# A change to a kernel

A Trainium2 kernel in raw Bass. Each change is traced through the code before it is run; then its result is given, and at the end why.

## The inputs

From the reference program:

~~~python
D_MODEL = 1024
BATCH = 1
SEQ = 128
DEPTH = 1
DEC_BATCH = 1
DEC_SEQ = 256
PAST_LEN = 128
GRID_W = 64
HY_WIDTH = D_MODEL // 4
RG_WIDTH = D_MODEL // 4
HG_WIDTH = D_MODEL // 4
RET_WIDTH = D_MODEL - HY_WIDTH - RG_WIDTH - HG_WIDTH
HY_ORDER = 2
HY_SHORT = 3
HY_EMB = 33
HY_BANDS = (HY_EMB - 1) // 2
HY_FFN = 64
HY_DECAY_TARGET = 1e-2
HY_DECAY_SHORT = 0.3
HY_DECAY_LONG = 1.5
RG_HEADS = 8
RG_HEAD_DIM = RG_WIDTH // RG_HEADS
RG_CONV = 4
RG_C = 8.0
HG_HEADS = 4
HG_DK = HG_WIDTH // HG_HEADS
HG_DV = HG_WIDTH // HG_HEADS
HG_CHUNK = 32
RET_HEADS = 4
RET_DH = RET_WIDTH // RET_HEADS
RET_CHUNK = 64
ROPE_BASE = 10000.0
N_EXPERTS = 16
N_GROUPS = 4
E_PER_GROUP = N_EXPERTS // N_GROUPS
TOP_K = 2
D_EXPERT = 512
N_MOD = 6
EPS = 1e-6
PROJ_SPLITS = ((HY_ORDER + 1) * HY_WIDTH, RG_WIDTH, RG_WIDTH,
               HG_WIDTH, HG_WIDTH, HG_WIDTH, HG_WIDTH, HG_WIDTH,
               RET_WIDTH, RET_WIDTH, RET_WIDTH, RET_WIDTH)
PROJ_WIDTH = sum(PROJ_SPLITS)
~~~

The reference program's inputs, by name, type and shape:

~~~text
x_prompt: float32 [1, 128, 1024]
x_sample: float32 [1, 256, 1024]
state_rglru: float32 [1, 1, 2, 256]
state_hgrn: float32 [1, 1, 2, 4, 64, 64]
state_ret: float32 [1, 1, 2, 4, 64, 64]
c: float32 [1, 1024]
c_ctx: float32 [1024]
norm1: float32 [1, 1024]
norm2: float32 [1, 1024]
norm_final: float32 [1024]
w_ada: float32 [1, 1024, 6144]
b_ada: float32 [1, 6144]
w_in: float32 [1, 1024, 3584]
w_out: float32 [1, 1024, 1024]
hy_conv_w: float32 [1, 3, 768]
hy_conv_b: float32 [1, 768]
hy_w1: float32 [1, 33, 64]
hy_b1: float32 [1, 64]
hy_w2: float32 [1, 64, 64]
hy_b2: float32 [1, 64]
hy_w3: float32 [1, 64, 1024]
hy_d: float32 [1, 2, 256]
rg_conv_w: float32 [1, 4, 256]
rg_conv_b: float32 [1, 256]
rg_wa: float32 [1, 2, 8, 32, 32]
rg_ba: float32 [1, 2, 256]
rg_wx: float32 [1, 2, 8, 32, 32]
rg_bx: float32 [1, 2, 256]
rg_lambda: float32 [1, 2, 256]
hg_lb: float32 [1, 2, 256]
hg_norm: float32 [1, 256]
ret_decay: float32 [1, 2, 4]
w_router: float32 [1024, 16]
router_bias: float32 [16]
w_gate: float32 [1, 16, 1024, 512]
w_up: float32 [1, 16, 1024, 512]
w_down: float32 [1, 16, 512, 1024]
~~~

## The kernel

This version passes the check below. Parts that the changes do not touch are left out, as marked.

~~~python
import math
from contextlib import ExitStack
import numpy as np
import concourse.bass as bass
from concourse import mybir
ALU = mybir.AluOpType
ACT = mybir.ActivationFunctionType
AX = mybir.AxisListType
F32 = mybir.dt.float32
I32 = mybir.dt.int32
U8 = mybir.dt.uint8
F16 = mybir.dt.float16
P = 128
D = 1024
KT = D // P
CTX, LAT = 128, 256
TOK = CTX + LAT
NT = TOK // P
NMOD = 6
CW = 512
ADA_CHUNKS = NMOD * D // CW
E, FE, NG = 16, 512, 4
ROWS = 96
PACK = CW - P
SMALL, NBIG, HALF = 64, 4, 256
OVBASE = NBIG * ROWS + (E - NBIG) * SMALL
OVER = 2 * TOK // (SMALL + 1)
EPS = 1e-6
# ... lines 29 to 98 left out
    half = (p % DH) // 2
# ... lines 100 to 133 left out
def backbone_step(nc, cols, A, O):
# ... lines 135 to 141 left out
    with ctx:
        def sem(name):
            return ctx.enter_context(nc.semaphore(name))
        def alloc(stack, name, shape, dt=F32):
            return stack.enter_context(nc.sbuf_tensor(name, shape, dt))
# ... lines 147 to 152 left out
        XS = sb("XS", [P, 8 * PADW])
# ... lines 154 to 168 left out
        stat = sb("stat", [P, 4, 16])
# ... lines 170 to 179 left out
        ident = C("ident")
# ... lines 181 to 183 left out
        x_in = XS[:, 0:NT * D].rearrange("p (j d) -> p j d", j=NT)
# ... lines 185 to 192 left out
        HX = mb("HX", [P, 2, 2 * TOK])
# ... lines 194 to 255 left out
        slot += [eb(f"slot{i}", [P, KT, CW]) for i in range(NS, 2 * NS)]
        xe = [eb(f"xe{i}", [P, D]) for i in range(2)]
        xeTa = eb("xeTa", [P, 2, KT, ROWS])
        xeT = [xeTa[:, i] for i in range(2)]
        he = eb("he", [P, 2, FE])
        heT = eb("heT", [P, 3, P])
        ye = [eb(f"ye{i}", [P, D]) for i in range(2)]
        GX = eb("GX", [P, 4, CW])
        G2 = GX[:, :, :].rearrange("p (c h) n -> p c (h n)", c=2)
        gw = eb("gw", [P, NT, 2])
        lst = eb("lst", [P, NT * E], I32)
        rows = eb("rows", [P, NT, 2], I32)
        further_passes = eb("further_passes", [1, 1 + OVER], I32)
        OV = eb("OV", [P, 12, E])
        hTf = hT[:, :, :].rearrange("p k n -> p (k n)")
        g1f = G1[:, :, :].rearrange("p c n -> p (c n)")
        spent = cols["dft_ctx"][0]
        assert cols["mask_b"][0] + P - spent >= (KT - 1) * CW
        third_gate = [const[:, spent + k * CW:spent + k * CW + CW] for k in range(KT - 1)] + [GX[:, 0, :]]
        third_up = [GX[:, k, :] for k in range(1, 4)] + [g1f[:, k * CW:k * CW + CW] for k in range(4)] + \
                   [hTf[:, 2 * CW:3 * CW]]
# ... lines 277 to 283 left out
        PT = hTf[:, 0:2 * E * E].rearrange("p (i n e) -> p i n e", i=2, n=E)
        perm = eb("perm", [1, E], I32)
        SEL1 = hTf[:, 0:NT * P].rearrange("p (j n) -> p j n", j=NT)
        ONE = hTf[:, CW:CW + NT * ROWS].rearrange("p (j n) -> p j n", j=NT)
        OT = hTf[:, CW:CW + 2 * OVER * E].rearrange("p (i n e) -> p i n e", i=2, n=OVER)
# ... lines 289 to 295 left out
        SELW = eb("SELW", [P, D])
        third_down = [[hTf[:, 3 * CW:4 * CW], hTf[:, 4 * CW:5 * CW]], [badarf[:, 0:CW], badarf[:, CW:2 * CW]],
                      [SELW[:, 0:CW], SELW[:, CW:2 * CW]], [hTf[:, 5 * CW:6 * CW], badarf[:, 2 * CW:3 * CW]]]
        tri16 = eb("tri16", [P, 2, P], F16)
        hot = eb("hot", [P, NT, E], F16)
        h2tok = [xe[0], xe[1], ye[0]]
        YG = [[hTf[:, j * D:j * D + D] for j in range(NT)], [SELW[:, :], xe[0][:, :], xe[1][:, :]]]
        SO = hTf[:, 0:2 * NT * P].rearrange("p (i n) -> p i n", i=2 * NT)
        OX = hTf[:, 0:KT * ROWS].rearrange("p (k n) -> p k n", k=KT)
        yps = [y[:, 0:2 * HALF].rearrange("p (h c) -> p h c", h=2) for y in ye]
        xeTs = [xeTa[:, i].rearrange("p k n -> p (k n)")[:, 0:KT * SMALL].rearrange("p (k n) -> p k n", n=SMALL)
                for i in range(2)]
        yp = [y[:, 0:2 * PACK].rearrange("p (h c) -> p h c", h=2) for y in ye]
        LGT = he[:, 0, 0:TOK]
        DIAG = he[:, 1, 0:TOK].rearrange("p (j n) -> p j n", j=NT)
        spread_over = const[:, cols["dft_ctx"][0]:cols["dft_ctx"][0] + 2 * D]
# ... lines 312 to 320 stand in the diff
        moe.close()
        XR = x_in
        psum = ctx.enter_context(nc.psum_tensor("psum", [P, 8, 512], F32))
        filled = [sem(f"filled{b}") for b in range(8)]
        emptied = [sem(f"emptied{b}") for b in range(8)]
        loaded = [sem(f"loaded{i}") for i in range(2 * NS)]
        s = {name: sem(name) for name in (
# ... lines 328 to 330 left out
            "fin_out", "fin_ready", "fin_sq", "norm_var", "norm_rstd", "frs_sqrt", "frs_eps", "fs_ready", "fsq_ready",
            "fu_arg", "fu_sin", "g_silu", "gate_done", "gelu_arg", "gelu_t", "h2_out",
            "h_ready", "hg_abs", "hg_qk", "hg_texp", "hg_tx", "ho_ready", "ht_filled", "ht_ready", "hy_done", "late_in", "wr_in", "lev_arg", "lev_exp",
            "lev_ready", "hg_wexp", "ho_gate", "ro_gate", "gelu", "sp_ready", "logits_exp", "mod1", "n2_ready", "n2_sq", "nf_in", "pads",
            "pool_step", "qd", "res_in", "rg_a", "rg_b", "rg_b2", "rgo", "ro_ready",
# ... lines 336 to 342 stand in the diff
            return not isinstance(n, int) or n >= NBIG
        def by_pairs(n):
            return isinstance(n, int) and NBIG <= n < E - 1 and of_set(n) < 2
        def width(n):
            return HALF if small(n) else PACK
        norms = ("x", "ho", "ro", "n2", "fin")
        uses = {}
        def claim(eng, key):
# ... lines 351 to 354 left out
            return psum[:, n % 8, :]
        def fill(ins, key):
            ins.then_inc(filled[uses[key] % 8], 1)
        def take(eng, key):
            n = uses[key]
            eng.wait_ge(filled[n % 8], n // 8 + 1)
            return psum[:, n % 8, :]
# ... lines 362 to 370 left out
        def further(eng):
            eng.wait_ge(s["route2"], 1)
            return eng.value_load(further_passes[0:1, 0:1], min_val=0, max_val=OVER)
        def tile(j):
            return slice(j * P, j * P + P)
# ... lines 376 to 393 left out
        for half in range(2):
            ret_loads.append((SC16[half * 64:half * 64 + 64, 12:16].rearrange("p (d t) -> p d t", d=2),
                              A["ret_decay"].rearrange("b d (t h) -> h b d t", h=2)[half].to_broadcast([64, 2, 2])))
        @block.tensor
        def _(pe):
            mm = nc.tensor.matmul
            tr = nc.tensor.transpose
# ... lines 401 to 448 left out
            pe.wait_ge(s["xn_ready"], 1)
# ... lines 450 to 506 left out
            def level(lev):
                pe.wait_ge(s["lev_ready"], lev + 1)
                qa, ka = (QB, KB) if lev < NLEV - 1 else (HQ, KB)
                first = [claim(pe, ("lev", lev, par)) for par in range(2)]
                third = [claim(pe, ("lev2", lev, par)) for par in range(2)]
                for b in (2, 0, 1):
                    for t in range(2):
                        a = t * TOK + b * P
                        for par in range(2):
                            o, c = (third, t) if b == 2 else (first, 2 * b + t)
                            rp = slice(par * 64, par * 64 + 64)
                            last = mm(o[par][:, tile(c)], ka[rp, a:a + P], qa[rp, a:a + P], start=True, stop=True,
                                      tile_position=(64 * par, 0))
# ... lines 520 to 559 left out
            for j in range(NT):
                o = claim(pe, ("ho", j))
                first = True
# ... lines 563 to 565 left out
                if j > 0:
                    for d in range(2):
                        w = (j - 1) if d == 0 else (2 - j)
                        for t in range(2):
                            mm(o[:, t * P:t * P + P], (W, LF)[d][:, d, t * TOK + j * P:t * TOK + j * P + P],
                               HGS[:, w, d, t, :], start=first, stop=False, skip_group_check=True)
                            first = False
                for t in range(2):
                    for par in range(2):
# ... lines 575 to 577 left out
                        first = False
# ... lines 579 to 581 left out
            def turn(name, src, ready, count):
# ... lines 583 to 589 left out
            pe.wait_ge(s["xc_ready"], 1)
# ... lines 591 to 682 left out
            for j in range(NT):
                o = claim(pe, ("ro", j))
                first = True
# ... lines 686 to 690 left out
                if j > 0:
                    for d in range(2):
                        for t in range(2):
                            mm(o[:, tile(t)], QD[:, d, t, (j - 1) * P:j * P], RS[:, d, t, :],
                               start=first, stop=False, skip_group_check=True)
                            first = False
                for h in range(4):
                    c = slice(h * 64, h * 64 + 64)
                    if j == 0:
                        last = mm(o[:, c], WC[:, h % 2, h // 2, :], TMR[:, 0, c], start=first, stop=True,
                                  skip_group_check=True)
                        first = False
                    else:
                        for st in range(2):
                            a = st * LAT + (j - 1) * P
                            last = mm(o[:, c], WL[:, h, a:a + P], TMR[:, 1 + st, c], start=False, stop=(st == 1),
                                      skip_group_check=True)
# ... lines 708 to 740 left out
            pe.wait_ge(s["wr_pad"], 1)
# ... lines 742 to 758 left out
            def keep_busy(key, count):
                o = claim(pe, key)
                for i in range(count):
                    last = mm(o[:, 0:TOK], ident, XR[:, i, 0:TOK], start=True, stop=True)
# ... lines 763 to 778 left out
            pe.wait_ge(s["sel"], 1)
            for half in range(2):
                o = claim(pe, ("first", half))
                for kt in range(KT // 2):
                    c = kt * ROWS
                    for j in range(NT):
                        last = mm(o[:, c:c + ROWS], h2tok[j][:, tile(half * 4 + kt)], ONE[:, j, :], start=(j == 0),
                                  stop=(j == NT - 1), skip_group_check=True)
                fill(last, ("first", half))
                if half == 0:
                    o = claim(pe, "lst2")
                    pe.wait_ge(s["sel"], 2)
# ... lines 791 to 794 left out
            held = [uses[("first", half)] % 8 for half in range(2)]
# ... lines 796 to 798 left out
            def later_lists(j):
                pe.wait_ge(s["sel"], j + 3)
                for e in range(2, E):
                    last = mm(psum[:, 7, e:e + 1], SEL[:, e, :], tokid16[:, j:j + 1], start=(j == 0 and e == 2),
                              stop=(j == NT - 1), skip_group_check=True)
                last.then_inc(s["sel_used"], 1)
            def packed(bank, x, w, terms, between=()):
                for k in range(terms):
                    if k in between:
                        later_lists(between.index(k) + 1)
                    for g in range(3):
                        mm(psum[32 * g:32 * g + 32, bank, 0:PACK], x(k, g), w(k)[:, 0:PACK], start=(k == 0),
                           stop=(k == terms - 1), tile_position=(0, 32 * g))
                    for g in range(3):
                        last = mm(psum[96:128, bank, tile(g)], x(k, g), w(k)[:, PACK:CW], start=(k == 0 and g == 0),
                                  stop=(k == terms - 1), skip_group_check=True, tile_position=(0, 96))
                return last
# ... lines 816 to 824 stand in the diff
                    for kt in range(KT // 2):
                        last = tr(psum[:, 0, tile(kt)], src[:, tile(kt)], ident)
                    return last
                for kt in range(KT):
                    c = kt % 4 * ROWS
                    last = tr(psum[:, kt // 4, c:c + ROWS], src[0:ROWS, tile(kt)], ident[0:ROWS, 0:ROWS])
                return last
            def turn_h(p, n=0):
                for q in range(2 if small(n) else 3):
                    c = slice(q, HALF, 2) if by_pairs(n) else tile(q)
                    last = tr(psum[:, 4, tile(q)], he[:, p, c], ident)
                return last
# ... lines 837 to 849 stand in the diff
                return [t[:, k, :] for k in range(KT)]
            def halves_of(t):
                return [[t[:, 2 * q + half, :] for half in range(2)] for q in range(FE // P)]
            def load_x(n):
# ... lines 854 to 862 left out
                return halves_of(slot[home(p, k)]) if k == 2 else rows_of(slot[home(p, k)])
            def gate(n):
                if not (isinstance(n, int) and n == 0):
                    pe.wait_ge(s["xt_ready"], n)
# ... lines 867 to 872 stand in the diff
                    mm(psum[:, 7, 32:32 + E - NBIG], C("twice"), OV[:, 10, NBIG:E], start=True, stop=True,
                       skip_group_check=True).then_inc(s["sel_used"], 1)
                if n > 0:
                    pe.wait_ge(s["h_ready"], n)
                up(p, 3, w, n).then_inc(s["up_done"], 1)
                if n == 12:
                    spread_rows(0)
# ... lines 880 to 893 stand in the diff
                turn_h(p, n).then_inc(s["ht_filled"], 1)
# ... lines 895 to 909 stand in the diff
                if n > 0:
                    pe.wait_ge(s["ya"], n)
                    pe.wait_ge(s["yb"], n)
                down(0, w, n)
                down(1, w, n).then_inc(s["down_done"], 1)
            def down_by_pieces():
                w = weights(E - 1, 2)
                for k in range(FE // P):
                    if k > 0:
                        name, count = (("third_gate", 32), ("third_up", 48), ("third_down", 80))[k - 1]
                        pe.wait_ge(s[name], count * (use(11) + 1) + 16)
                    for half in range(2):
# ... lines 922 to 933 stand in the diff
                for g in range(4):
                    n, r = (P, 32 * g + c) if i < 4 else (32, 4 * h + g)
# ... lines 936 to 953 stand in the diff
            gate(0)
# ... lines 955 to 961 stand in the diff
                pe.wait_ge(s["yb"], 12)
                for o in range(OVER):
                    pe.wait_ge(s["o_sel"], o + 1)
                    if o > 0:
                        pe.wait_ge(s["o_lst"], o)
                    for i in range(2 * NT):
                        last = mm(psum[:, 7, 0:1], SO[:, i, :], C("tokid")[:, i % NT:i % NT + 1],
                                  start=(i == 0), stop=(i == 2 * NT - 1))
                    last.then_inc(s["o_selm"], 1)
                with pe.Fori(0, OVER) as o:
# ... lines 972 to 978 left out
                    turn_h(1).then_inc(s["o_ht"], 1)
                    pe.wait_ge(s["o_htr"], o + 1)
                    down(0, third_down)
# ... lines 982 to 1000 stand in the diff
                count[0] += 1
                ins.then_inc(s[name], 1)
                eng.wait_ge(s[name], count[0])
            return link
        @block.sync
        def _(sp):
# ... lines 1007 to 1011 left out
            def load_pre(i):
# ... lines 1013 to 1016 left out
                sp.dma_start(slot[i % NS][:, :, :], src_of[kind][:, n * CW:n * CW + CW].rearrange(split, p=P)
                             ).then_inc(loaded[i % NS], 16)
            for i in range(len(PRE) - 1):
                load_pre(i)
                if i == 1:
                    sp.dma_start(x_in[:, 0, :], A["x_prompt"][0]).then_inc(s["x_in"], 16)
                    sp.dma_start(x_in[:, 1:3, :], A["x_sample"][0].rearrange("(j p) d -> p j d", p=P)
                                 ).then_inc(s["x_in"], 16)
# ... lines 1025 to 1030 left out
            def load_expert(e, p, k, it, signal=None, n=0):
# ... lines 1032 to 1034 left out
                if k == 2:
# ... lines 1036 to 1039 left out
                    else:
                        dst = flat.rearrange("p (k d) -> p k d", d=D)
# ... lines 1042 to 1045 left out
                sp.dma_start(dst, src).then_inc(loaded[home(p, k)] if signal is None else signal, 16)
# ... lines 1047 to 1050 left out
            def pieces(t, a, n):
                return t[:, a * CW:(a + n) * CW].rearrange("p (k n) -> p k n", n=CW)
            def third_gate_a(e, signal=s["third_gate"]):
                sp.dma_start(pieces(const[:, spent:spent + (KT - 1) * CW], 0, KT - 1), source(e, 0)[:, 0:KT - 1, :]
                             ).then_inc(signal, 16)
            def third_gate_b(e, signal=s["third_gate"]):
                sp.dma_start(GX[:, 0:1, :], source(e, 0)[:, KT - 1:KT, :]).then_inc(signal, 16)
            def third_up_a(e, signal=s["third_up"]):
                sp.dma_start(GX[:, 1:4, :], source(e, 1)[:, 0:3, :]).then_inc(signal, 16)
            def third_up_b(e, signal=s["third_up"]):
                sp.dma_start(pieces(g1f, 0, 4), source(e, 1)[:, 3:7, :]).then_inc(signal, 16)
            def third_up_c(e, signal=s["third_up"]):
                sp.dma_start(pieces(hTf, 2, 1), source(e, 1)[:, 7:8, :]).then_inc(signal, 16)
            def third_down_a(e, signal=s["third_down"]):
                sp.dma_start(hTf[:, 3 * CW:5 * CW], source(e, 2)[:, 0, :]).then_inc(signal, 16)
                sp.dma_start(hTf[:, 5 * CW:6 * CW], source(e, 2)[:, 3, 0:CW]).then_inc(signal, 16)
            def third_down_b(e, signal=s["third_down"]):
                sp.dma_start(badarf[:, 0:2 * CW], source(e, 2)[:, 1, :]).then_inc(signal, 16)
                sp.dma_start(badarf[:, 2 * CW:3 * CW], source(e, 2)[:, 3, CW:D]).then_inc(signal, 16)
            def third_down_c(e, signal=s["third_down"]):
                sp.dma_start(SELW[:, :], source(e, 2)[:, 2, :]).then_inc(signal, 16)
# ... lines 1072 to 1087 left out
            sp.wait_ge(s["x1"], NT)
# ... lines 1089 to 1097 left out
            sp.wait_ge(s["sel_used"], NT)
# ... lines 1099 to 1141 left out
        def _(pool):
# ... lines 1143 to 1149 left out
            def rstd(kind, dst, src):
                pool.wait_ge(s["norm_var"], norms.index(kind) + 1)
# ... lines 1152 to 1163 left out
            pool.dma_start(A["y_rows"][OVBASE - 2 * SMALL:OVBASE, :], T[0:2 * SMALL, 6192:6192 + D]).then_inc(s["y_zero"], 16)
# ... lines 1165 to 1199 left out
            pool.dma_start(G1[:, :, :], A["gate_rows"][0:1].to_broadcast([P, 2, D])).then_inc(s["g1_in"], 16)
            for j in range(NT):
                take(pool, ("ro", j))
            pool.dma_start(XR[:, 0, :], A["x_prompt"][0]).then_inc(s["res_in"], 16)
            pool.dma_start(XR[:, 1:3, :], A["x_sample"][0].rearrange("(j p) d -> p j d", p=P)).then_inc(s["res_in"], 16)
            pool.dma_start(VR[0:KT, :], A["norm_final"].rearrange("(r n) -> r n", n=P)).then_inc(s["nf_in"], 16)
            rstd("ro", stat[:, 3, 0:12], stat[:, 2, 0:12])
            for j in range(NT):
                pool.wait_ge(s["norm_var"], norms.index("n2") + 1 + j)
                g.tensor_tensor(stat[:, 1, j:j + 1], stat[:, 0, j:j + 1], mhalf[:, 0:1], ALU.pow).then_inc(s["norm_rstd"], 1)
# ... lines 1210 to 1224 left out
            for n in range(1, E):
# ... lines 1226 to 1228 left out
                elif n == 2:
                    pool.wait_ge(s["lists"], 1)
                elif n == NBIG:
                    pool.wait_ge(s["lists"], 2)
# ... lines 1233 to 1237 left out
                if small(n):
                    to, of, by = xe[n % 2][:, 0:CW], A["h2_rows"].rearrange("t (h c) -> (t h) c", h=2), lst[:, n:n + 1]
                else:
                    to, of, by = xe[n % 2][0:ROWS, :], A["h2_rows"], lst[0:ROWS, n:n + 1]
# ... lines 1242 to 1251 left out
            for j in range(NT):
                pool.wait_ge(s["norm_var"], norms.index("fin") + NT + j)
                g.tensor_tensor(stat[:, 1, j:j + 1], stat[:, 0, j:j + 1], mhalf[:, 0:1], ALU.pow).then_inc(s["norm_rstd"], 1)
        @block.scalar
        def _(act):
# ... lines 1257 to 1289 left out
            act.wait_ge(s["x_in"], 32)
            for j in range(NT):
                last = a(junk[:, j * D:j * D + D], x_in[:, j, :], ACT.Square, accum_out=stat[:, 2, j:j + 1])
            last.then_inc(s["x_sq"], 1)
# ... lines 1294 to 1460 left out
            for j in range(NT):
                o = take(act, ("ro", j))
                a(RO[:, j, :], o[:, 0:HYC], ACT.Copy)
                give(a(RO2[:, j, :], o[:, 0:HYC], ACT.Square), ("ro", j))
# ... lines 1465 to 1468 left out
            for j in range(NT):
                act.wait_ge(s["x1"], j + 1)
                a(h2tok[j][:, :], XR[:, j, :], ACT.Square, accum_out=stat[:, 2, j:j + 1]).then_inc(s["n2_sq"], 1)
# ... lines 1472 to 1486 left out
                    by_k = h2tok[j][:, :].rearrange("p (k m) -> p k m", k=KT)
                    give(a(by_k[:, :, half * 64:half * 64 + 64], o[:, :].rearrange("p (m k) -> p k m", k=KT), ACT.Copy
                           ), ("h2", j, half))
# ... lines 1490 to 1498 stand in the diff
                act.dma_start(rows.rearrange("r (h c) -> r h c", h=2)[:, :, 0:PACK], yp[p][0:ROWS, :, :]
                              ).then_inc(signal, 16)
                act.dma_start(rows.rearrange("(g r) (h c) -> r h g c", g=3, h=2)[:, :, :, PACK:CW],
                              yp[p][ROWS:P, :, :].rearrange("r h (g c) -> r h g c", g=3)).then_inc(signal, 16)
            def xt_out(n, p, reused):
# ... lines 1504 to 1506 left out
                if small(n):
                    a(xeTs[p].rearrange("p k n -> p (k n)"), psum[:, 0, :], ACT.Copy).then_inc(s["xt_ready"], 1)
                else:
                    a(xeTa[:, p].rearrange("p (b k) n -> p b (k n)", b=2), psum[:, 0:2, 0:KT // 2 * ROWS], ACT.Copy
                      ).then_inc(s["xt_ready"], 1)
            def gate_silu(n, p, reused):
# ... lines 1513 to 1515 left out
                a(he[:, p, 0:width(n)], psum[:, 2, 0:width(n)], ACT.Silu).then_inc(s["g_silu"], 1)
            def spread_out(i):
                act.wait_ge(s["spread"], i + 1)
                to = G2[:, i // 2, i % 2 * CW:i % 2 * CW + CW] if i < 4 else NF[:, i % 2 * CW:i % 2 * CW + CW]
                a(to, psum[:, (1, 7)[i % 2], :], ACT.Copy).then_inc(s["g2_out"], 1)
            def experts(it, first, last_pair):
                for p in range(2):
                    n = 2 * it + p
                    if n == 12:
                        spread_out(0)
                        spread_out(1)
                    if n + 1 < E:
                        gate_silu(n + 1, 1 - p, not (first and p == 0))
                    if not last_pair:
                        xt_out(n + 2, p, True)
                    if n in (12, 13):
                        spread_out(2 * n - 22)
                        spread_out(2 * n - 21)
                    if n >= E - 2:
                        break
                    act.wait_ge(s["down_done"], n + 1)
                    if not first:
                        act.wait_ge(s[f"y_out{p}"], 32 * it)
                    a((yps if small(n) else yp)[p][:, 0, :], psum[:, 5, 0:width(n)], ACT.Copy).then_inc(s["ya"], 1)
                    act.wait_ge(s["ya"], n + 1)
                    act.wait_ge(s["yb"], n + 1)
                    if small(n):
                        write_small(n, p, s[f"y_out{p}"])
                    else:
                        write_rows(n * ROWS, p, s[f"y_out{p}"])
            for half in range(2):
                o = take(act, ("first", half))
                give(a(xeTa[:, 0, half * 4:half * 4 + 4, :].rearrange("p k n -> p (k n)"), o[:, 0:4 * ROWS], ACT.Copy
                       ), ("first", half))
            xt_out(1, 1, False)
            gate_silu(0, 0, False)
            experts(0, True, False)
            experts(1, False, False)
            for it in range(2, 6):
                experts(it, False, False)
            with act.If(further(act) > 0):
                with act.Fori(0, OVER) as o:
                    act.wait_ge(s["o_xt"], o + 1)
                    a(OX.rearrange("p (b k) n -> p b (k n)", b=2), psum[:, 0:2, 0:KT // 2 * ROWS], ACT.Copy
                      ).then_inc(s["o_xtr"], 1)
                    act.wait_ge(s["o_up"], o + 1)
                    a(he[:, 1, 0:PACK], psum[:, 2, 0:PACK], ACT.Silu).then_inc(s["o_silu"], 1)
                    act.wait_ge(s["o_y"], o + 1)
                    write_rows(o * ROWS + OVBASE, 1, s["o_out"])
                    act.wait_ge(s["o_out"], 32 * o + 32)
            experts(6, False, False)
            experts(7, False, True)
# ... lines 1568 to 1576 stand in the diff
                act.dma_start(dst, XR[:, j, :]).then_inc(s["fin_out"], 16)
            act.wait_ge(s["fin_out"], 16 * NT)
        @block.vector
        def _(dve):
            link = steps(dve, "dve_step")
            v = nc.vector
            v.memset(wr[:, KT * E:], 0.0).then_inc(s["wr_pad"], 1)
# ... lines 1584 to 1628 left out
            dve.wait_ge(s["x_sq"], 1)
            v.tensor_scalar(stat[:, 0, 0:NT], stat[:, 2, 0:NT], 1.0 / D, EPS, ALU.mult, ALU.add).then_inc(s["norm_var"], 1)
# ... lines 1631 to 1633 left out
            last.then_inc(s["xn_ready"], 1)
# ... lines 1635 to 1653 left out
            v.tensor_scalar(FRS, FRS, EPS, None, ALU.add).then_inc(s["frs_eps"], 1)
# ... lines 1655 to 1713 left out
            def level_args(lev):
                h = LEVELS[lev]
                for d in range(2):
                    x0, x1, x = halves(HX[:, d, :], h)
# ... lines 1718 to 1720 left out
                    v.tensor_tensor(e1, x1, ref, ALU.subtract).then_inc(s["lev_arg"], 1)
# ... lines 1722 to 1790 left out
            conv(lambda t: XC[:, t, :], lambda t: CU[:, 6 + t, :], 4, 2, lambda k, t: col("rcw", 2 * k + t),
                 lambda t: col("rcb", t), range(2)).then_inc(s["xc_ready"], 1)
# ... lines 1793 to 1824 left out
            def head_norm(name, x, x2, gate, meanwhile):
# ... lines 1826 to 1832 left out
                dve.wait_ge(s["norm_rstd"], norms.index(name) + 1)
# ... lines 1834 to 1967 left out
            def norm2_diag(j):
                dve.wait_ge(s["norm_rstd"], norms.index("n2") + 1 + j)
                v.tensor_scalar(DIAG[:, j, :], ident, stat[:, 1, j:j + 1], None, ALU.mult).then_inc(s["n2_ready"], 1)
# ... lines 1971 to 1983 left out
            residual(0, 1).then_inc(s["x1"], 1)
            residual(1, 0)
            norm2_var(0)
            residual(1, 1).then_inc(s["x1"], 1)
# ... lines 1988 to 1991 left out
            residual(2, 1).then_inc(s["x1"], 1)
# ... lines 1993 to 2003 left out
            dve.wait_ge(s["norm_rstd"], norms.index("n2") + NT)
# ... lines 2005 to 2048 left out
            cnt, more, upto, base, shift, key, pos, first, cap = (OV[:, i, :] for i in (0, 1, 2, 3, 4, 5, 6, 8, 9))
# ... lines 2050 to 2054 left out
            v.tensor_tensor(ONE, C("count")[:, 0:ROWS].unsqueeze(1).to_broadcast([P, NT, ROWS]),
                            R[10][:, :, 0:1].to_broadcast([P, NT, ROWS]), ALU.is_equal).then_inc(s["sel"], 1)
            v.tensor_tensor(SEL1, C("count")[:, 0:P].unsqueeze(1).to_broadcast([P, NT, P]),
                            R[10][:, :, 1:2].to_broadcast([P, NT, P]), ALU.is_equal).then_inc(s["sel"], 1)
            modrow_out(11)
            def selection(j):
                if j > 0:
                    dve.wait_ge(s["sel_used"], j)
                v.tensor_tensor(SEL[:, 2:E, :], C("count")[:, 0:P].unsqueeze(1).to_broadcast([P, E - 2, P]),
                                R[10][:, j, 2:E].unsqueeze(2).to_broadcast([P, E - 2, P]), ALU.is_equal).then_inc(s["sel"], 1)
# ... lines 2065 to 2077 left out
            v.tensor_scalar(cap, pos, float(NBIG), float(ROWS - SMALL), ALU.is_lt, ALU.mult)
            link(v.tensor_scalar(first, pos, float(NBIG), float(ROWS - SMALL), ALU.min, ALU.mult))
            v.tensor_scalar(cap, cap, float(SMALL), None, ALU.add)
            link(v.scalar_tensor_tensor(first, pos, float(SMALL), first, ALU.mult, ALU.add))
            link(v.tensor_tensor(shift, cnt, cap, ALU.subtract))
            link(v.tensor_scalar(more, shift, 0.0, None, ALU.is_gt))
            for m in range(1, (TOK - SMALL - 1) // ROWS + 1):
                link(v.scalar_tensor_tensor(more, shift, float(m * ROWS), more, ALU.is_gt, ALU.add))
            selection(1)
            link(v.tensor_tensor_scan(upto, C("ones")[:, 0:E], more, 0.0, ALU.mult, ALU.add))
            link(v.tensor_tensor(base, upto, more, ALU.subtract))
            link(v.tensor_scalar(shift, base, float(ROWS), float(OVBASE), ALU.mult, ALU.add))
            link(v.tensor_tensor(shift, shift, cap, ALU.subtract))
            link(v.tensor_tensor(shift, shift, first, ALU.subtract))
# ... lines 2092 to 2094 left out
            link(v.tensor_tensor(R[8], R[8], first.unsqueeze(1).to_broadcast([P, NT, E]), ALU.add))
            selection(2)
            for k in range(2):
                link(v.tensor_tensor(R[9], R[8], R[3 + k], ALU.mult))
                link(v.tensor_reduce(GR[:, 0, k * NT:k * NT + NT], R[9], AX.X, ALU.add))
                link(v.tensor_copy(rows[:, :, k], GR[:, 0, k * NT:k * NT + NT]))
# ... lines 2101 to 2108 left out
            dve.wait_ge(s["sel_used"], NT)
            link(v.tensor_tensor(PT[:, 1, 2:E, 2:E], PT[:, 0, 2:E, 2:E],
                                 psum[:, 7, 2:E].unsqueeze(1).to_broadcast([P, E - 2, E - 2]), ALU.mult))
            link(v.tensor_reduce(OV[:, 10, 2:E], PT[:, 1, 2:E, 2:E], AX.X, ALU.add))
            v.tensor_copy(lst[:, 2:NBIG], OV[:, 10, 2:NBIG]).then_inc(s["lists"], 1)
            v.tensor_copy(further_passes[0:1, 1:1 + OVER], OV[0:1, 7, 0:OVER])
            v.tensor_copy(further_passes[0:1, 0:1], upto[0:1, E - 1:E]).then_inc(s["route2"], 1)
            def last_places():
# ... lines 2117 to 2119 left out
                for i in range(2):
                    of = PT[:, 0, E - 2 + i, :].unsqueeze(1).to_broadcast([P, NT, E])
                    v.tensor_tensor(R[8], R[10], of, ALU.mult)
                    link(v.tensor_tensor(R[9], R[5], of, ALU.mult))
                    v.tensor_reduce(seat[i], R[8], AX.X, ALU.add)
                    link(v.tensor_reduce(share[i], R[9], AX.X, ALU.add))
            def chosen_rows(i):
# ... lines 2127 to 2139 stand in the diff
                    if halves and p == 0:
                        dve.wait_ge(s["sel_used"], NT + 1)
                        v.tensor_scalar(lst[:, NBIG:E], psum[:, 7, 32:32 + E - NBIG], C("upper"), None, ALU.add
                                        ).then_inc(s["lists"], 1)
                    dve.wait_ge(s["g_silu"], n + 1)
# ... lines 2145 to 2150 stand in the diff
                    v.tensor_copy(heT[:, :, :].rearrange("p q n -> p (q n)")[:, 0:c], psum[:, 4, 0:c]).then_inc(s["ht_ready"], 1)
                    if n == 12:
                        for i in range(4):
# ... lines 2154 to 2167 stand in the diff
                        dve.wait_ge(s[f"y_out{p}"], 32 * it)
                    v.tensor_copy((yps if small(n) else yp)[p][:, 1, :], psum[:, 6, 0:c]).then_inc(s["yb"], 1)
            experts(0, True)
            experts(1, False, halves=True)
            last_places()
            for it in range(2, 6):
                experts(it, False)
            def further_rows():
                link_further = steps(dve, "o_step")
                for o in range(OVER):
# ... lines 2178 to 2184 left out
                    v.tensor_copy(lsto[:, o:o + 1], psum[:, 7, 0:1]).then_inc(s["o_lst"], 1)
                dve.wait_ge(s["y_out1"], 32 * 6)
                with dve.Fori(0, OVER) as o:
                    dve.wait_ge(s["o_silu"], o + 1)
                    v.tensor_tensor(he[:, 1, 0:PACK], he[:, 1, 0:PACK], psum[:, 3, 0:PACK], ALU.mult).then_inc(s["o_h"], 1)
                    dve.wait_ge(s["o_ht"], o + 1)
                    v.tensor_copy(heT[:, :, :].rearrange("p q n -> p (q n)"), psum[:, 4, 0:PACK]).then_inc(s["o_htr"], 1)
                    dve.wait_ge(s["o_down"], o + 1)
                    v.tensor_copy(yp[1], psum[:, 5:7, 0:PACK]).then_inc(s["o_y"], 1)
# ... lines 2194 to 2227 stand in the diff
            final_rows(1)
            final_rows(2)
MOD_DVE, MOD_ACT = (0, 2, 4, 6, 1, 5), (3, 7)
TURN_HI = 6.28125
TURN_LO = 2 * math.pi - 6.28125
PI_DOWN = 3.1415925
def kernel(**inputs):
# ... lines 2235 to 2240 left out
    for name, a in list(inputs.items()) + [("const", big), ("z_table", z), ("window", win), ("masks", masks)]:
# ... lines 2242 to 2245 left out
        A[name] = nc.dram_tensor(f"in_{name}", a.shape, mybir.dt.from_np(a.dtype), kind="ExternalInput").ap()
    outs = (("y_prompt", (1, CTX, D)), ("y_sample", (1, LAT, D)), ("new_state_rglru", (1, 1, 2, HYC)),
# ... lines 2248 to 2250 left out
    A["h2_rows"] = nc.dram_tensor("h2_rows", (TOK, D), F32, kind="Internal").ap()
    A["gate_rows"] = nc.dram_tensor("gate_rows", (1, 2, D), F32, kind="Internal").ap()
    A["y_rows"] = nc.dram_tensor("y_rows", (OVBASE + OVER * ROWS, D), F32, kind="Internal").ap()
# ... lines 2254 to 2256 left out
~~~

## The check

Each version is built for the chip and then run in the instruction-level simulator with its race detector on. The run must end, and the outputs must be finite and agree with the reference within bounds. A version can fail by a data race, a semaphore race, a deadlock, NaN or inf, wrong values, a read of memory that it has not written, or a refusal by the build. The simulator fills memory that was never written with NaN and refuses most reads of bytes that still belong to an earlier tile.

## Change 1, to the kernel above

~~~diff
--- before.py
+++ after.py
@@ -312,9 +312,8 @@
         NF = spread_over[:, D:2 * D]
         SGD = [badarf[:, i * TOK:i * TOK + TOK].rearrange("p (j c n) -> p j c n", j=NT, c=2) for i in range(2)]
         SELT = [badarf[:, (2 + i) * TOK:(3 + i) * TOK] for i in range(2)]
-        YS = [[g1f[:, (2 * i + c) * CW:(2 * i + c + 1) * CW].rearrange("p (h n) -> p h n", h=2) for c in range(2)]
-              for i in range(2)]
-        G2P = spread_over[:, 0:D].rearrange("p (c h n) -> p c h n", c=2, h=2)
+        YS = [[g1f[:, (2 * i + c) * CW:(2 * i + c + 1) * CW] for c in range(2)] for i in range(2)]
+        G2P = spread_over[:, 0:D].rearrange("p (c n) -> p c n", c=2)
         seat = [GR[:, 1, i * 2 * NT:i * 2 * NT + NT] for i in range(2)]
         share = [GR[:, 1, i * 2 * NT + NT:i * 2 * NT + 2 * NT] for i in range(2)]
         SUM = ((1, 7), (0, 2), (3, 4))
@@ -336,7 +335,7 @@
             "rope", "route", "rs_ready", "rtail", "sel", "sel_used", "lists", "perm", "third_gate", "third_up", "third_down", "siluc",
             "sp_abs", "sp_in", "c_in", "filt1_in", "filt2_in", "win_in", "veca_in", "vecb_in", "ret_in", "bada_in", "zeroed",
             "mod_dve", "mod_act", "gate_w0", "gate_w1", "spread", "g2_out", "g1_in", "g2p_out", "state_out", "states0", "u_ready", "up_done",
-            "x1", "ys", "x2", "sums", "x_in", "x_sq", "wr_pad", "xc_ready", "xe0", "xe1", "xn_ready",
+            "x1", "ys", "x2", "sums", "zed", "x_in", "x_sq", "wr_pad", "xc_ready", "xe0", "xe1", "xn_ready",
             "xt_filled", "xt_ready", "y_out0", "y_out1", "ya", "yb", "z1")}
         block = ctx.enter_context(nc.Block())
         def small(n):
@@ -816,9 +815,8 @@
             def packed_small(bank, x, w, terms):
                 for k in range(terms):
                     for c in range(4):
-                        last = mm(psum[32 * c:32 * c + 32, bank, 0:HALF], x(k, c % 2),
-                                  w(k)[:, c // 2 * HALF:c // 2 * HALF + HALF], start=(k == 0), stop=(k == terms - 1),
-                                  tile_position=(0, 32 * c))
+                        last = mm(psum[32 * c:32 * c + 32, bank, 0:HALF], x(k, c % 2), w(k, c // 2), start=(k == 0),
+                                  stop=(k == terms - 1), tile_position=(0, 32 * c))
                 return last
             def turn_x(src, n=0):
                 if small(n):
@@ -837,13 +835,13 @@
             def up(p, bank, w, n=0, between=()):
                 if small(n):
                     return packed_small(bank, lambda k, g: xeTs[p][:, 2 * (k % 4) + k // 4, 32 * g:32 * g + 32],
-                                        lambda k: w[k], KT)
+                                        lambda k, q: w[k][:, q * HALF:q * HALF + HALF], KT)
                 return packed(bank, lambda k, g: xeT[p][:, k, 32 * g:32 * g + 32], lambda k: w[k], KT, between)
             def down(half, w, n=0):
                 if small(n):
                     return packed_small(5 + half, lambda k, g: heT[:, k % 2, k // 2 * SMALL + 32 * g:
                                                                    k // 2 * SMALL + 32 * g + 32],
-                                        lambda k: w[k][half], FE // P)
+                                        lambda k, q: w[k][q][:, half * HALF:half * HALF + HALF], FE // P)
                 return packed(5 + half, lambda q, g: heT[:, q, 32 * g:32 * g + 32] if q < 3 else heT[:, g, ROWS:P],
                               lambda q: w[q][half], FE // P)
             def rows_of(t):
@@ -867,6 +865,10 @@
                 up(n % 2, 2, weights(n, 0), n, (3, 6) if n == 0 else ()).then_inc(s["gate_done"], 1)
             def expert(n):
                 p = n % 2
+                if n == E - 1:
+                    pe.wait_ge(s["g_silu"], E)
+                    pe.wait_ge(s["xt_ready"], E - 1)
+                    whole(1, XR[:, 1, :], True)
                 w = weights(n, 1)
                 if n == 2:
                     pe.wait_ge(s["lists"], 1)
@@ -880,14 +882,16 @@
                     spread_rows(1)
                 if n + 1 < E:
                     pe.wait_ge(s["g_silu"], n + 1)
+                    if n == 13:
+                        pe.wait_ge(s["sel"], NT + 3)
+                        for i in range(2):
+                            for j in range(NT):
+                                last = tr(psum[:, (7, 1)[i], tile(j)], SGD[i][:, j].rearrange("p c n -> p (c n)"), ident)
+                            last.then_inc(s["sel_used"], 1)
+                    if n == E - 2:
+                        pe.wait_ge(s["g2_out"], 6)
+                        whole(0, XR[:, 0, :], True)
                     gate(n + 1)
-                else:
-                    pe.wait_ge(s["g_silu"], E)
-                    pe.wait_ge(s["xt_ready"], E - 1)
-                    pe.wait_ge(s["lists"], 4)
-                    pe.wait_ge(s["ys"], 2)
-                    chosen(0, 0, 0)
-                    chosen(0, 1, 0)
                 pe.wait_ge(s["h_ready"], n + 1)
                 if n > 0:
                     pe.wait_ge(s["ht_ready"], n)
@@ -895,15 +899,17 @@
                 if n + 2 < E:
                     load_x(n + 2)
                 if n in (12, 13):
+                    if n == 13:
+                        pe.wait_ge(s["lists"], 4)
                     spread_rows(2 * n - 22)
                     spread_rows(2 * n - 21)
                 if n == E - 1:
-                    chosen(0, 0, 1)
-                    chosen(0, 1, 1)
+                    pe.wait_ge(s["ys"], 2)
+                    chosen(0, 0)
                     pe.wait_ge(s["ht_ready"], E)
                     down_by_pieces().then_inc(s["down_done"], 1)
-                    chosen(0, 2, 0)
-                    chosen(0, 2, 1)
+                    chosen(0, 1)
+                    chosen(0, 2)
                     return
                 w = weights(n, 2)
                 pe.wait_ge(s["ht_ready"], n + 1)
@@ -922,12 +928,12 @@
                         for c in range(4):
                             a0 = k // 2 * SMALL + c % 2 * 32
                             last = mm(psum[32 * c:32 * c + 32, 5 + half, 0:HALF], heT[:, k % 2, a0:a0 + 32],
-                                      w[k][half][:, c // 2 * HALF:c // 2 * HALF + HALF], start=(k == 0),
+                                      w[k][c // 2][:, half * HALF:half * HALF + HALF], start=(k == 0),
                                       stop=(k == FE // P - 1), tile_position=(0, 32 * c))
                 return last
             def spread_rows(i):
                 if i >= 2:
-                    pe.wait_ge(s["g2_out"], i - 1)
+                    pe.wait_ge(s["g2_out"], min(i, 4) - (1 if i < 4 else 0))
                 c, h = i // 2, i % 2
                 if i == 4:
                     pe.wait_ge(s["nf_in"], 16)
@@ -936,18 +942,17 @@
                     last = mm(psum[:, (1, 7)[i % 2], tile(g)], ident[0:n, r:r + 1].to_broadcast([n, P]),
                               modrow[:, h, :] if i < 4 else VR[0:n, :], start=(g == 0), stop=(g == 3), skip_group_check=True)
                 last.then_inc(s["spread"], 1)
-            steps_done = []
-            def chosen(i, j, turn):
-                if turn:
-                    pe.wait_ge(s["sums"], steps_done.index((i, j, 0)) + 1)
-                for c in range(2):
-                    h = (c + turn) % 2
-                    r = slice(c * SMALL, c * SMALL + SMALL)
-                    last = mm(psum[:, SUM[j][h], c * HALF:c * HALF + HALF], SELT[i][r, tile(j)],
-                              YS[i][min(j, 1)][r, h, :], start=(i == 0 and turn == 0), stop=(i == 1), skip_group_check=True,
-                              tile_position=(c * SMALL, 0))
-                last.then_inc(s["sums"], 1)
-                steps_done.append((i, j, turn))
+            def chosen(i, j):
+                for q in range(2):
+                    r = slice(q * SMALL, q * SMALL + SMALL)
+                    last = mm(psum[:, SUM[j][q], :], SELT[i][r, tile(j)], YS[i][min(j, 1)][r, :],
+                              start=(i == 0 and j == 2), stop=(i == 1), skip_group_check=True,
+                              tile_position=(q * SMALL, 0))
+                return last
+            def whole(j, rows, first):
+                for q in range(2):
+                    mm(psum[:, SUM[j][q], :], ident, rows[:, q * CW:q * CW + CW], start=first, stop=False,
+                       skip_group_check=True)
             later_lists(0)
             for half in range(2):
                 taken(pe, ("first", half))
@@ -955,7 +960,20 @@
             load_x(1)
             for n in range(12):
                 expert(n)
-            with pe.If(further(pe) > 0):
+            def last_experts():
+                for n in range(12, E):
+                    expert(n)
+                for j in range(NT):
+                    if j < 2:
+                        pe.wait_ge(s["zed"], j + 1)
+                        whole(j, YG[0][j], False)
+                    if j == 0:
+                        pe.wait_ge(s["ys"], 4)
+                    chosen(1, j).then_inc(s["sums"], 1)
+            more = further(pe)
+            with pe.If(more < 1):
+                last_experts()
+            with pe.If(more > 0):
                 pe.wait_ge(s["g_silu"], 13)
                 pe.wait_ge(s["xt_ready"], 13)
                 pe.wait_ge(s["ya"], 12)
@@ -982,19 +1000,7 @@
                     down(1, third_down).then_inc(s["o_down"], 1)
                 pe.wait_ge(s["o_y"], OVER)
                 pe.wait_ge(s["o_lst"], OVER)
-            expert(12)
-            expert(13)
-            pe.wait_ge(s["sel"], NT + 3)
-            pe.wait_ge(s["g2_out"], 6)
-            for i in range(2):
-                for j in range(NT):
-                    last = tr(psum[:, (7, 1)[i], tile(j)], SGD[i][:, j].rearrange("p c n -> p (c n)"), ident)
-                last.then_inc(s["sel_used"], 1)
-            expert(E - 2)
-            expert(E - 1)
-            pe.wait_ge(s["ys"], 4)
-            for j, turn in ((0, 0), (1, 0), (0, 1), (2, 0), (1, 1), (2, 1)):
-                chosen(1, j, turn)
+                last_experts()
         def steps(eng, name):
             count = [0]
             def link(ins):
@@ -1490,9 +1496,8 @@
             def write_small(n, p, signal):
                 first = n * SMALL + NBIG * (ROWS - SMALL)
                 rows = A["y_rows"][first:first + SMALL, :] if isinstance(n, int) else A["y_rows"][bass.ds(first, SMALL), :]
-                for h in range(2):
-                    act.dma_start(rows.rearrange("r (h c) -> r h c", h=2)[:, :, h * HALF:h * HALF + HALF],
-                                  yps[p][h * SMALL:h * SMALL + SMALL, :, :]).then_inc(signal, 16)
+                for q in range(2):
+                    act.dma_start(rows[:, q * CW:q * CW + CW], ye[p][q * SMALL:q * SMALL + SMALL, 0:CW]).then_inc(signal, 16)
             def write_rows(first, p, signal):
                 rows = A["y_rows"][first:first + ROWS, :] if isinstance(first, int) else \
                     A["y_rows"][bass.ds(first, ROWS), :]
@@ -1568,9 +1573,14 @@
             for j in range(NT):
                 act.wait_ge(s[f"fin_in{j}"], 32)
                 a(YG[0][j], YG[0][j], ACT.Copy, scale=gw[:, j, 0:1]).then_inc(s["fin_w"], 1)
-            for j in range(NT):
-                act.wait_ge(s["x2"], j + 1)
-                a(YG[1][j], XR[:, j, :], ACT.Square, accum_out=stat[:, 2, j:j + 1]).then_inc(s["fin_sq"], 1)
+            for j in range(2):
+                act.wait_ge(s["sums"], j + 1)
+                for h in range(2):
+                    last = a(YG[1][j][:, h * CW:h * CW + CW], psum[:, SUM[j][h], :], ACT.Square,
+                             accum_out=stat[:, 2, 2 * j + h:2 * j + h + 1])
+                last.then_inc(s["fin_sq"], 1)
+            act.wait_ge(s["x2"], 1)
+            a(YG[1][2], XR[:, 2, :], ACT.Square, accum_out=stat[:, 2, 4:5]).then_inc(s["fin_sq"], 1)
             for j in range(NT):
                 dst = O["y_prompt"][0] if j == 0 else O["y_sample"][0, (j - 1) * P:j * P, :]
                 act.wait_ge(s["fin_ready"], j + 1)
@@ -2127,13 +2137,18 @@
                 dve.wait_ge(s["g2p_out"], 4)
                 dve.wait_ge(s["down_done"], E - 1 + i)
                 for c in range(2):
-                    v.tensor_tensor(YS[i][c], psum[:, 5:7, 0:HALF], G2P[:, c], ALU.mult).then_inc(s["ys"], 1)
+                    v.tensor_tensor(YS[i][c].rearrange("p (h n) -> p h n", h=2), psum[:, 5:7, 0:HALF],
+                                    G2P[:, c].rearrange("p (h n) -> p h n", h=2), ALU.mult).then_inc(s["ys"], 1)
             def gated(j):
                 dve.wait_ge(s["g2_out"], 6)
                 dve.wait_ge(s["fin_w"], j + 1)
                 link(v.scalar_tensor_tensor(YG[0][j], YG[1][j], gw[:, j, 1:2], YG[0][j], ALU.mult, ALU.add))
-                link(v.tensor_tensor(YG[0][j], YG[0][j], G2[:, min(j, 1), :], ALU.mult))
-                link(v.tensor_tensor(XR[:, j, :], XR[:, j, :], YG[0][j], ALU.add))
+                last = v.tensor_tensor(YG[0][j], YG[0][j], G2[:, min(j, 1), :], ALU.mult)
+                if j < 2:
+                    last.then_inc(s["zed"], 1)
+                else:
+                    link(last)
+                    link(v.tensor_tensor(XR[:, j, :], XR[:, j, :], YG[0][j], ALU.add))
             def experts(it, first, last_pair=False, halves=False):
                 for p in range(2):
                     n = 2 * it + p
@@ -2145,6 +2160,10 @@
                     dve.wait_ge(s["up_done"], n + 1)
                     c = width(n)
                     v.tensor_tensor(he[:, p, 0:c], he[:, p, 0:c], psum[:, 3, 0:c], ALU.mult).then_inc(s["h_ready"], 1)
+                    if n == 13:
+                        for i in range(2):
+                            dve.wait_ge(s["sel_used"], NT + 2 + i)
+                            v.tensor_copy(SELT[i], psum[:, (7, 1)[i], 0:TOK]).then_inc(s["lists"], 1)
                     dve.wait_ge(s["ht_filled"], n + 1)
                     if not (first and p == 0):
                         dve.wait_ge(s["down_done"], n)
@@ -2154,14 +2173,14 @@
                             dve.wait_ge(s["g2_out"], i + 1)
                             for q in range(2):
                                 r = slice(q * SMALL, q * SMALL + SMALL)
-                                a0 = i % 2 * CW + q * HALF
-                                last = v.tensor_copy(G2P[r, i // 2, i % 2, :], G2[r, i // 2, a0:a0 + HALF])
+                                if i % 2 == q:
+                                    last = v.tensor_copy(G2P[r, i // 2, :], G2[r, i // 2, q * CW:q * CW + CW])
                             last.then_inc(s["g2p_out"], 1)
                     if n >= E - 2:
-                        gated(0 if n == E - 2 else 2)
+                        if n == E - 1:
+                            gated(0)
+                            gated(1)
                         chosen_rows(n - (E - 2))
-                        if n == E - 2:
-                            gated(1)
                         continue
                     dve.wait_ge(s["down_done"], n + 1)
                     if not first:
@@ -2194,34 +2213,35 @@
                 dve.wait_ge(s["o_out"], 32 * OVER)
             with dve.If(further(dve) > 0):
                 further_rows()
-            experts(6, False)
             for i in range(2):
                 for j in range(NT):
                     last = v.tensor_scalar(SGD[i][:, j], C("count")[:, 0:SMALL].unsqueeze(1).to_broadcast([P, 2, SMALL]),
                                            seat[i][:, j:j + 1], share[i][:, j:j + 1], ALU.is_equal, ALU.mult)
             last.then_inc(s["sel"], 1)
-            for i in range(2):
-                dve.wait_ge(s["sel_used"], NT + 2 + i)
-                v.tensor_copy(SELT[i], psum[:, (7, 1)[i], 0:TOK]).then_inc(s["lists"], 1)
+            experts(6, False)
             experts(7, False)
             def final_var(j):
                 dve.wait_ge(s["fin_sq"], j + 1)
-                v.tensor_scalar(stat[:, 0, j:j + 1], stat[:, 2, j:j + 1], 1.0 / D, EPS, ALU.mult, ALU.add
+                of = stat[:, 2, 4:5]
+                if j < 2:
+                    of = stat[:, 3, j:j + 1]
+                    link(v.tensor_tensor(of, stat[:, 2, 2 * j:2 * j + 1], stat[:, 2, 2 * j + 1:2 * j + 2], ALU.add))
+                v.tensor_scalar(stat[:, 0, j:j + 1], of, 1.0 / D, EPS, ALU.mult, ALU.add
                                 ).then_inc(s["norm_var"], 1)
             def final_rows(j):
                 dve.wait_ge(s["norm_rstd"], norms.index("fin") + NT + j)
-                v.scalar_tensor_tensor(XR[:, j, :], XR[:, j, :], stat[:, 1, j:j + 1], NF, ALU.mult, ALU.mult
-                                       ).then_inc(s["fin_ready"], 1)
-            def final_sum(j):
-                dve.wait_ge(s["sums"], 6 + (3, 5, 6)[j])
                 for h in range(2):
                     c = slice(h * CW, h * CW + CW)
-                    last = v.tensor_tensor(XR[:, j, c], psum[:, SUM[j][h], :], XR[:, j, c], ALU.add)
-                last.then_inc(s["x2"], 1)
-            final_sum(0)
-            final_sum(1)
+                    last = v.scalar_tensor_tensor(XR[:, j, c], psum[:, SUM[j][h], :] if j < 2 else XR[:, j, c],
+                                                  stat[:, 1, j:j + 1], NF[:, c], ALU.mult, ALU.mult)
+                last.then_inc(s["fin_ready"], 1)
+            gated(2)
+            dve.wait_ge(s["sums"], NT)
+            for h in range(2):
+                c = slice(h * CW, h * CW + CW)
+                last = v.tensor_tensor(XR[:, 2, c], psum[:, SUM[2][h], :], XR[:, 2, c], ALU.add)
+            last.then_inc(s["x2"], 1)
             final_var(0)
-            final_sum(2)
             final_var(1)
             final_rows(0)
             final_var(2)
~~~

### Trace

1. Hunks in order.
- YS becomes four flat [128, 512] views of g1f; G2P becomes [128, 2, 512].
- A semaphore "zed" is added.
- `packed_small` takes w(k, q). Small `up` and `down`, and `down_by_pieces`, change which weight columns go to which 64 partitions (banks 2, 3, 5, 6).
- `expert` gains `whole(1, ...)` (banks 0, 2) at n=15 and `whole(0, ...)` (banks 1, 7) at n=14. The SGD transposes into banks 7 and 1 move into n=13. A `lists` wait of 4 comes before `spread_rows(4)`.
- The `spread_rows` wait on g2_out changes.
- `chosen` loses its turns; `whole` is new.
- Experts 12 to 15 sit in `last_experts`, placed in both `pe.If` branches.
- `write_small` writes column halves.
- ACT squares PSUM directly for j<2.
- DVE: new YS/G2P copies, SELT copies at n=13, `gated` order, SGD before experts(6), and a new tail.

2. Small down layout. Group c writes partitions 32c..32c+31, row block c%2, weights `w(k, c // 2)`, that is `w[k][q][:, half*HALF:...]`. Partition 64q+r of bank 5+half therefore holds columns 512q+256·half.. of row r. The yps copy puts half at 256·half, so `ye[p][64q.., 0:512]` is columns 512q..512q+511, and `write_small` stores exactly that. `down_by_pieces` reads both halves of w[k] after the wait for piece k, as its loop over half already did. The layout is consistent.

3. G2P and YS. For i=0..3, `if i % 2 == q` picks one q, so `last` is set each time: partitions 64q.. get `G2[r, i//2, 512q:512q+512]`. YS multiplies banks 5 and 6 by it in the same (h n) order. In `chosen`, row block q goes to bank `SUM[j][q]`, all 512 columns, K=64 at row tile 64q. The two row tiles land in different banks, so the row-tile collision the Trainium skill warns of under PSUM is avoided between them.

4. Accumulation flags. Banks 1,7 start with `whole(0, .., True)`, banks 0,2 with `whole(1, .., True)`, banks 3,4 with `start=(i == 0 and j == 2)`. Each bank is cleared once and later terms have start False. Banks 3 and 4 are cleared after the last `down_by_pieces`, which needs ht_ready 16 and so follows the DVE reads of both. These flags are right.

5. Bank freedom of the two wholes. At n=15 the waits g_silu 16 and xt_ready 15 cover the last reads of banks 2 and 0. At n=14, `pe.wait_ge(s["g2_out"], 6)` covers the spread reads of 1 and 7, and the SELT reads were covered by lists 4 at n=13. Both closed.

6. The moved transposes. Does anything order them after the previous readers of banks 7 and 1? The previous writers are `spread_rows(2)` and `spread_rows(3)` in expert 12: `psum[:, (1, 7)[i % 2]...]`, so i=2 is bank 1 and i=3 is bank 7. Their readers are ACT's `spread_out(2)` and `spread_out(3)`, which increment g2_out to 3 and 4. The old code waited g2_out 6 before the transposes; that wait now stands at n=14 and no longer precedes them.

7. PE waits from `spread_rows(3)` to the transposes, in order:
- Before spread 2 and 3: g2_out 1 and 2 (`min(i, 4) - 1`).
- Expert 12: weights(12,2), ht_ready 13, ya 12, yb 12, then down.
- Expert 13: weights(13,1), h_ready 13, up, g_silu 14, sel NT+3.
- Then `tr(psum[:, (7, 1)[i], tile(j)], ...)`.

8. What each implies about ACT. In ACT's `experts(6)` at n=12 the order is spread_out(0), spread_out(1), `gate_silu(13)`, `xt_out(14)`, spread_out(2), spread_out(3). gate_silu(13) makes g_silu 14, so `pe.wait_ge(s["g_silu"], 14)` shows only that spread_out(0) and (1) precede. ya 12 belongs to n=11, earlier still.

9. Could DVE carry the order? At n=12 DVE does h_ready 13, then the heT copy with ht_ready 13, and only after it `dve.wait_ge(s["g2_out"], i + 1)` for i=0..3. So ht_ready 13 and h_ready 13 predate DVE's wait for 4. yb 12 is for n=11. sel NT+3 is raised by SGD before `experts(6)`. h_ready 14, which would follow DVE's wait, is waited by PE after the transposes: `pe.wait_ge(s["h_ready"], n + 1)` comes below `gate(n + 1)`. No route closes there.

10. Could weights(13,1) carry it? The body of `weights` and the SP waits are left out. What is printed shows loaded semaphores for slots, and the spreads touch GX and NF, not slots; no printed line ties those loads to g2_out. The same holds in the further-passes branch, whose extra waits precede expert 12.

11. The `spread_rows(4)` wait, now g2_out 4, comes after the transposes, so it protects only its own write. Thus PE writes banks 7 and 1 over all 128 partitions while ACT's copies of spread 2 and 3 may still read them. The Trainium skill makes two engines on one bank × quadrant a collision unless a semaphore separates them. In practice up(13) takes time, but that is not an order.

12. The rest. `zed` is raised by gated(0), then gated(1); PE waits 1 and 2. ACT overwrites YG[1][j] after sums j+1, which follows zed j+1, so after gated's read. final_rows(0) on banks 1,7 follows final_var(1), hence ACT's squares. stat columns 0..4 match the accum writes. SGD overwrites badarf after DVE's down_done 12 wait, or after the further passes' o_down waits.

13. Hang check: at n=13 PE waits on no DVE result of n=13 before the transposes, and DVE's sel_used waits are met by them. The wait for lists 4 follows. At n=15 gated waits fin_w, which ACT raises after experts(7). PE's down for 15 needs ht_ready 16, raised before gated. No cycle appears.

14. Weighing: layout, flags and counts hold. The one fault is the lost ordering of ACT's reads of spreads 2 and 3 against the moved SGD transposes in banks 1 and 7. A race detector should report it on the branch taken, unless an unseen load wait happens to order it. The forecast is a data race.

Verdict before the run: it fails with a data race (chance of passing: 14 in 100).

### Result

The version failed with a data race.

~~~text
PsumBankConflict: PSUM bank conflict (core 0): PE WRITE(psum) and the earlier Activation READ(psum) both use PSUM bank 7, partitions 0-31, and nothing orders them: the earlier instruction is Activation instruction #277 and engine PE is only synchronized with Activation instructions through #274.
Prior Instruction I-6075 : ACT Activation wait:S[spread]>=4 out=[dt.float32@GX_set+1536:[[2048, 128], [1, 512]]] in=[dt.float32@psum_set+3584:[[4096, 128], [1, 512]], 0, 1, 0] func=ActivationFunctionType.Copy  update:S[g2_out]++1
Current Instruction I-3278 :  PE Matmult wait:S[sel]>=6 out=[dt.float32@psum_set+3584:[[4096, 128], [1, 128]]] in=[dt.float32@const_set:[[5186, 128], [1, 128]], dt.float32@badar_set:[[1536, 128], [1, 128]]] start_tensor_calc=True stop_tensor_calc=True is_transpose=True tile_size=(128, 128) tile_position=(0, 0) 
~~~

## Trying a fix

Steps 6 to 9 found this. I-6075, Activation #277 (`spread>=4`), is `spread_out(3)` reading bank 7; I-3278, with `sel>=6`, is the moved transpose. PE knows Activation only through #274. A wait for `g2_out` 4 before both banks' transposes must restore the order.

~~~diff
--- before.py
+++ after.py
@@ -884,4 +884,5 @@
                     pe.wait_ge(s["g_silu"], n + 1)
                     if n == 13:
+                        pe.wait_ge(s["g2_out"], 4)
                         pe.wait_ge(s["sel"], NT + 3)
                         for i in range(2):
~~~

A `g2_out` count of 4 means that `spread_out(2)` and `spread_out(3)` have finished, so banks 1 and 7 are both free. Both need only `spread` 3 and 4, which PE raises in expert 12, and the earlier ACT work needs only expert 12's `gate(13)` and `load_x(14)`; no cycle arises. Counts 5 and 6 need spreads that PE issues after this wait. The remaining risk is a later fault in the new tail, the doubled `last_experts` or left-out loads. Chance of passing: 82 in 100.

The patched version passed the check.

The run confirms that the one wait cures the race and that no further fault shows in the simulator; the patched version was not run on a chip. It holds the transposes behind copies 2 and 3. The transposes into bank 7 come first, so a count of 3 would not do. Behind it, the waits for 4 in `spread_rows(4)` and `spread_rows(5)` are redundant. The forecast's "needs only" is false: `spread_out(0)` and `spread_out(1)` also need `spread` 1 and 2. The waits inside `gate_silu` and `xt_out` are in left-out lines, so it is the run, not the printed code alone, that shows that no cycle arises.

## Why change 1 failed

The deciding rule is in the message and in the Trainium skill's PSUM page: two engines on one bank and quadrant need a semaphore between them. Before the change, `pe.wait_ge(s["g2_out"], 6)` stood ahead of the transposes. On a chip an overlap raises `PSUM_COLLISION` and gives colliding reads wrong data. Whether the two overlap in time there was not run; the missing order is a real hazard.

The trace in hindsight. The forecast of a data race was right, and steps 6 to 9 decided it. Step 10 left open whether an unprinted load wait orders the pair; the message settles that doubt. Step 1 is false where it says that small `up` changes its weight columns (banks 2 and 3): `w[k][:, q * HALF:q * HALF + HALF]` with `q` = `c // 2` is the slice that `packed_small` took before, so only small `down` and `down_by_pieces` change (banks 5 and 6). The verdict does not rest on it. The deadlock and layout steps agree with the run of the patched version, which differs from the failing one by the one wait.

To carry over. When PE writes to a PSUM bank are moved earlier past a wait, find the last access to each bank and quadrant by each other engine. Check that a wait still ahead of the write counts the increment of that access or one ordered after it, directly or through another engine. An increment that the same engine made before the access is not enough.
